# A change to a kernel

A Trainium2 kernel in raw Bass. Each change is traced through the code before it is run; then its result is given, and at the end why.

## The inputs

From the reference program:

~~~python
D_MODEL = 1024
BATCH = 1
SEQ = 256
DEPTH = 1
HEAD_DIM = 64
NSA_HEADS = 8
NSA_GROUPS = 2
NSA_REP = NSA_HEADS // NSA_GROUPS
CMP_BLOCK = 32
CMP_STRIDE = 16
CMP_HIDDEN = 256
SEL_BLOCK = 64
SEL_TOPK = 16
NSA_WINDOW = 512
NSA_QBLOCK = 128
SWA_HEADS = 8
SWA_KV_HEADS = 2
SWA_REP = SWA_HEADS // SWA_KV_HEADS
SWA_WINDOW = 128
SWA_QBLOCK = 128
D_FF = 4 * D_MODEL
NUM_BUCKETS = 32
MAX_DISTANCE = 1024
N_BIAS_HEADS = NSA_HEADS + SWA_HEADS
RMS_EPS = 1e-6
NSA_Q_DIM = NSA_HEADS * HEAD_DIM
NSA_KV_DIM = NSA_GROUPS * HEAD_DIM
SWA_Q_DIM = SWA_HEADS * HEAD_DIM
SWA_KV_DIM = SWA_KV_HEADS * HEAD_DIM
IN_SIZES = (NSA_Q_DIM,) + (NSA_KV_DIM,) * 6 + (3 * NSA_HEADS, SWA_Q_DIM, SWA_KV_DIM, SWA_KV_DIM, D_MODEL, D_MODEL)
IN_DIM = int(sum(IN_SIZES))
IN_OFFSETS = tuple(int(o) for o in np.cumsum(IN_SIZES)[:-1])
EPS = 1e-6
POOL_WINDOWS = (2, 4, 8, 16)
POOL_GROUPS = 4
POOL_WIDTH = D_MODEL // 2
POOL_GROUP_DIM = POOL_WIDTH // POOL_GROUPS
DN_HEADS = 8
CONV_WIDTH = 4
def setup_inputs(seed=0):
    out = dict(first_inputs(seed))
    for name, value in second_inputs(seed + 1).items():
        if name != "x":
            out[name + "_2"] = value
    return out
def setup_inputs(seed=0):
    import zlib
    import numpy as np
    out = dict(_drawn_inputs(seed))
    spreads = {}
    factors = {'attn_sinks': 6.288, 'dn_norm_w_2': 4.043, 'ffn_norm_w_2': 2.957}
    for name, (base, spread) in spreads.items():
        noise = np.random.default_rng([zlib.crc32(name.encode()), seed]).standard_normal(out[name].shape)
        drawn = base * np.exp(spread * noise) if base else spread * noise
        out[name] = jnp.asarray(drawn.astype(out[name].dtype))
    for name, factor in factors.items():
        out[name] = (out[name] * factor).astype(out[name].dtype)
    return out
~~~

## The kernel

This version passes the check below. Parts that the changes do not touch are left out, as marked.

~~~python
import math
import numpy as np
import concourse.bass as bass
from concourse import mybir
from concourse.alu_op_type import AluOpType as ALU
F32 = mybir.dt.float32
F32R = mybir.dt.float32r
U32 = mybir.dt.uint32
ACT = mybir.ActivationFunctionType
AX = mybir.AxisListType.X
P = 128
SEQ = 256
TT = SEQ // P
D = 1024
KC = D // P
HEADS = 8
HD = 64
CMP_BLOCK, CMP_STRIDE = 32, 16
N_CMP = (SEQ - CMP_BLOCK) // CMP_STRIDE + 1
D_FF = 4 * D
EPS = 1e-6
# ... lines 22 to 25 left out
CHUNK = 64
N_CHUNKS = SEQ // CHUNK
LEVELS = 6
UNITS = TT * HEADS
N_KEYS = 128
TOPK = 16
# ... lines 32 to 110 left out
def build(nc, x, consts, params, gains, weights, keys_in, expert_down, expert_up, out):
    offset = {}
    def sb(name, shape, dt=F32):
# ... lines 114 to 116 left out
        return nc.alloc_sbuf_tensor_at(name, shape, F32R, offset=offset[under] + 4 * lo)
    cst = sb("constants", [P, N_CONST])
    par = sb("parameters", [P, N_PARAM])
    ring = sb("weight_ring", [P, RING, SLAB])
    h_tok = sb("residual", [P, TT, D])
    uT = sb("normed_T", [P, KC, SEQ])
    gain_bc = sb("gain_rows", [P, 2, D])
    stat = sb("norm_stats", [P, 3, 8, 16])
    WORK = 30240
    work = sb("work", [P, WORK])
# ... lines 127 to 129 left out
    def C(name):
        lo, n = CONST[name]
        return cst[:, lo:lo + n]
# ... lines 133 to 135 left out
    def view(tensor, lo, *dims):
        n = int(np.prod(dims))
        names = [f"d{i}" for i in range(len(dims))]
        v = tensor[:, lo:lo + n]
        if len(dims) == 1:
            return v
        return v.rearrange(f"p ({' '.join(names)}) -> p {' '.join(names)}",
                           **{a: s for a, s in zip(names[1:], dims[1:])})
# ... lines 144 to 171 left out
    branch_out = view(work, 24576, TT, D)
    normed = view(work, 26624, TT, D)
# ... lines 174 to 181 left out
    sq_junk = work[:, 28672:28672 + 1024]
# ... lines 183 to 209 left out
    normed2 = view(work, 12384, TT, D)
    xn = view(work, 0, TT, D)
    q_peer = view(work, 2048, 16, SEQ)
    key_scores = view(work, 6144, UNITS, 2, N_KEYS)
# ... lines 214 to 220 stand in the diff
    cand = view(work, routing + 256, 16, 16)
    cand_left = view(work, routing + 512, 256)
# ... lines 223 to 264 left out
    def S(name):
        if name not in sems:
            sems[name] = nc.alloc_semaphore(name)
        return sems[name]
    bank_full = [nc.alloc_semaphore(f"bank{b}_full") for b in range(8)]
    bank_free = [nc.alloc_semaphore(f"bank{b}_free") for b in range(8)]
# ... lines 271 to 276 left out
    def full(eng, name, bank=0):
        b, n = filled[name, bank]
        eng.wait_ge(bank_full[b], n)
        return psum[:, b, :]
    def freeing(eng):
        def free(ins, name, bank=0):
            b, n = filled[name, bank]
            ins.then_inc(bank_free[b], 1)
            eng.wait_ge(bank_free[b], n)
        return free
    signalled = {}
    def landed(eng, name):
        signalled[name] = signalled.get(name, 0) + 1
        eng.wait_ge(S(name), signalled[name])
# ... lines 291 to 296 stand in the diff
    def half_views(h):
        n, name, cut = SPLIT_SLABS[h // 2]
        kcs = 4 if name == "mlp_out" else KC
        hi = w_hi[HI_PLACES[h]][:, :].rearrange("p (k n) -> p k n", k=KC if cut == "features" else kcs // 2)
        loaded, low = (t[:, n % RING, :].rearrange("p (k n) -> p k n", k=kcs) for t in (ring, w_lo))
        if cut == "features":
            part = slice((h % 2) * 256, (h % 2) * 256 + 256)
            return loaded[:, :, part], low[:, :, part], hi
        part = slice((h % 2) * kcs // 2, (h % 2 + 1) * kcs // 2)
        return loaded[:, part, :], low[:, part, :], hi
    def half_read(eng, h):
        n, name, cut = SPLIT_SLABS[h // 2]
        if name == "mlp_out":
            eng.wait_ge(S("mlp_out_half_read"), h - HIDDEN_HALF + 1)
# ... lines 311 to 315 left out
    with block as block:
        @block.tensor
        def _(pe):
            next_bank = [0]
            slab_n = [0]
            def open_bank(name, i=0):
                b = next_bank[0]
                next_bank[0] = (b + 1) % 8
                if fills[b]:
                    pe.wait_ge(bank_free[b], fills[b])
                fills[b] += 1
                filled[name, i] = (b, fills[b])
                return psum[:, b, :]
            def close_bank(ins, name, i=0):
                ins.then_inc(bank_full[filled[name, i][0]], 1)
# ... lines 331 to 335 left out
            def slab_read(name, i=0):
                slab_last.append(filled[name, i])
# ... lines 338 to 352 stand in the diff
                for i in range(n_banks):
                    ps = open_bank(name, i)
# ... lines 355 to 358 left out
                    close_bank(ins, name, i)
                slab_read(name, n_banks - 1)
# ... lines 361 to 385 left out
            def split_rows(name, src_hi, src_lo, width, bank=0):
                banks = [open_bank(name, bank + t) for t in range(TT)]
                for part in range(2):
                    hi, lo = take_half()
                    for t in range(TT):
                        tok = slice(t * P, (t + 1) * P)
                        for k in range(KC // 2):
                            c = part * KC // 2 + k
                            ins = three(banks[t][:, 0:width], src_hi[:, c, tok], src_lo[:, c, tok], hi[:, k, 0:width], lo[:, k, 0:width],
                                        c == 0, c == KC - 1)
                        if part:
# ... lines 397 to 404 stand in the diff
            pe.wait_ge(S("more_constants_loaded"), 16)
            pe.wait_ge(S("parameters_loaded"), 16)
            buckets = C("buckets").rearrange("p (a m) -> p a m", a=2)
            for table in range(2):
                for h in range(HEADS):
                    ps = open_bank(f"bias{table}", h)
                    col = table * HEADS + h
                    close_bank(mm(ps[:, 0:BIAS_ROW], PR("rel_bias")[0:33, col:col + 1].to_broadcast([33, P]),
# ... lines 413 to 415 left out
            def att_scores(n):
                br, t = ATT[n]
                width = (t + 1) * P
# ... lines 419 to 539 left out
            def token_major_out(name, src, ready, count):
                pe.wait_ge(ready, count)
                for half in range(2):
                    w = take_slab().rearrange("p (k n) -> p k n", k=KC)
                    for t in range(TT):
                        ps = open_bank(name, half * TT + t)
                        for k in range(KC):
                            ins = mm(ps[:, :], src[:, k, t * P:(t + 1) * P], w[:, k, :], k == 0, k == KC - 1)
                        close_bank(ins, name, half * TT + t)
                    slab_read(name, half * TT + TT - 1)
# ... lines 550 to 557 stand in the diff
                split_features(f"mlp_in{s}")
            for t in range(TT):
                for half in range(2):
                    open_bank("mlp_out", 2 * t + half)
# ... lines 562 to 571 stand in the diff
                            ins = three(psum[:, b, :], hidden_hi[:, f, tok], hidden_lo[:, f, tok], hi[:, k, cols], lo[:, k, cols],
                                        f == 0, f == 31)
                            if f == 31:
                                close_bank(ins, "mlp_out", 2 * t + half)
                if j < 15:
                    ins.then_inc(S("mlp_out_half_read"), 1)
                    if j % 2:
# ... lines 579 to 586 stand in the diff
                pe.wait_ge(S("squares_ready"), s + 1)
                for i in range(2):
                    ps = open_bank(f"ssq{s}", i)
                    for a in range(2):
                        ins = mm(ps[:, a * SEQ:(a + 1) * SEQ], C("ones"), square_buf[:, s % 2, 2 * i + a, :])
                    close_bank(ins, f"ssq{s}", i)
            for s in range(6):
                feature_major(f"qkv{s}", uT, KC)
                if s == 0:
                    ps = open_bank("beta_a")
# ... lines 597 to 692 left out
            for c in range(N_CHUNKS):
                t, r = c // 2, (c % 2) * CHUNK
                rows = slice(r, r + CHUNK)
                cols = slice(t * P + r, t * P + r + CHUNK)
# ... lines 697 to 724 left out
            for i in range(4):
                ps = open_bank("dn_T", i)
# ... lines 727 to 730 left out
                close_bank(ins, "dn_T", i)
            for i in range(4):
                drained(pe, "dn_T", i)
# ... lines 734 to 741 stand in the diff
                feature_major(f"query{s}", uT, KC)
                if s == 0:
# ... lines 744 to 746 left out
                for t in range(TT):
                    ps = open_bank(f"key_scores{s}", t)
# ... lines 749 to 751 left out
                    close_bank(ins, f"key_scores{s}", t)
# ... lines 753 to 755 left out
            def up_step(n, t, first=False, last=False):
                for i in range(TOPK):
                    s = i % UP_ROWS
                    pe.wait_ge(S("diag_ready"), n * TOPK + i + 1)
                    pe.wait_ge(up_in[s], 16 * ((n * TOPK + i) // UP_ROWS + 1))
                    for half in range(2):
                        ins = mm(psum[:, filled["y", 2 * t + half][0], :], diags[:, i % DIAGS, :], up_rows[s][:, half * 512:(half + 1) * 512],
                                 first and i == 0, last and i == TOPK - 1)
                    ins.then_inc(S("up_used"), 1)
            for n in range(UNITS):
                up_step(n, n % 2, first=n < TT, last=n >= UNITS - TT)
        @block.vector
        def _(dve):
            free = freeing(dve)
            chained = [0]
            V = nc.vector
            def settle(ins):
# ... lines 773 to 796 stand in the diff
                    ps = full(dve, name, i)
                    free(V.tensor_tensor(uT[:, 2 * i:2 * i + 2, :], ps.rearrange("p (a n) -> p a n", a=2),
                                         bc(g[:, 2 * i:2 * i + 2], [P, 2, SEQ], 2), ALU.mult), name, i)
            def drain_T_low(name, gain):
                g = PR(gain)
# ... lines 802 to 807 left out
                                                      in1=u_hi[:, c, :].bitcast(F32), op0=ALU.mult, op1=ALU.subtract)
                    free(last, name, i)
# ... lines 810 to 817 stand in the diff
                ps = full(dve, "mix_T", i)
                for a in range(2):
                    c = 2 * i + a
                    last = V.tensor_scalar(u_hi[:, c, :], ps[:, a * SEQ:(a + 1) * SEQ], g_mix[:, c:c + 1], None, ALU.mult)
                settle(last)
# ... lines 823 to 826 left out
                free(last, "mix_T", i)
            def att_softmax(n):
                br, t = ATT[n]
                width = (t + 1) * P
# ... lines 831 to 846 left out
            def att_combine(n):
# ... lines 848 to 858 left out
                dst = o_swa[:, t, :] if br == 2 else (o_nsa[:, t, :] if br == 0 else o_tmp)
# ... lines 860 to 864 left out
            def drain_cmp_in():
                for kv in range(2):
                    ps = full(dve, "cmp_kv", kv).rearrange("p (g m c l) -> p g m c l", g=2, c=8, l=2)
                    for lp in range(2):
                        rows = slice(lp * HD, (lp + 1) * HD)
                        for a in range(2):
                            for g in range(2):
                                dst = cmp_in[rows, kv, a * 8:(a + 1) * 8, g * 16:g * 16 + N_CMP]
# ... lines 873 to 928 left out
            for t in range(TT):
# ... lines 930 to 933 left out
                V.tensor_tensor(o_nsa[:, t, :], o_nsa[:, t, :], o_tmp, ALU.add).then_inc(S("o_nsa_ready"), 1)
# ... lines 935 to 943 left out
            for i in range(4):
# ... lines 945 to 947 left out
                c = slice(2 * i, 2 * i + 2)
                settle(V.tensor_tensor(mixed_T[:, c, :], mixed_T[:, c, :], gate_a[:, c, :], ALU.add))
                settle(V.tensor_copy(mixed_hi[:, c, :], mixed_T[:, c, :]))
# ... lines 951 to 970 stand in the diff
                    f = 4 * s + 2 * i
                    drained(dve, f"mlp_in{s}", i)
                    hid = hidden[:, f:f + 2, :]
                    settle(V.tensor_tensor(hid, hid, hid, ALU.mult))
                    settle(V.tensor_copy(hidden_hi[:, f:f + 2, :], hid))
# ... lines 976 to 984 stand in the diff
            def conv(s):
                for i in range(2):
                    drained(dve, f"qkv{s}", i)
                for j in range(CONV_TAPS):
                    for a in range(4):
                        c = 4 * s + a
                        src = pre[:, c, j:j + SEQ]
                        if j == 0:
                            last = V.tensor_scalar(post[:, c, :], src, cw[:, c, 0:1], None, ALU.mult)
                        else:
                            last = V.scalar_tensor_tensor(out=post[:, c, :], in0=src, scalar=cw[:, c, j:j + 1], in1=post[:, c, :],
                                                          op0=ALU.mult, op1=ALU.add)
# ... lines 997 to 1129 left out
            for n in range(2):
                u = slice(8 * n, 8 * n + 8)
                sq = X[:, u, :]
                settle(V.tensor_tensor(sq, o_tok[:, u, :], o_tok[:, u, :], ALU.mult))
                settle(V.reduce_sum(stat[:, 0, 5, 8 * n:8 * n + 8], sq, AX))
            V.tensor_scalar(stat[:, 1, 5, :], stat[:, 0, 5, :], 1.0 / P, EPS, ALU.mult, ALU.add).then_inc(S("variance_ready"), 1)
            landed(dve, "variance_ready")
            for i in range(4):
                if i == 0:
                    drained(dve, "gate2_a0", 1)
# ... lines 1140 to 1146 stand in the diff
            drained(dve, "z0", 1)
            drained(dve, "z1", 1)
# ... lines 1149 to 1154 left out
            for i in range(4):
# ... lines 1156 to 1159 left out
                last = V.tensor_tensor(mixed2_T[:, 2 * i:2 * i + 2, :], mixed2_T[:, 2 * i:2 * i + 2, :], gate_b2[:, 2 * i:2 * i + 2, :], ALU.add)
            last.then_inc(S("mixed2_ready"), 1)
            landed(dve, "mixed2_ready")
            for half in range(2):
                for t in range(TT):
                    i = half * TT + t
                    ps = full(dve, "mix_out", i)
                    hcol = h_tok[:, t, half * 512:(half + 1) * 512]
# ... lines 1168 to 1175 stand in the diff
                    chain(V.max(top_v[:, half, 0:8], values))
                    chain(V.match_replace(left[:, half, :], top_v[:, half, 0:8], values, -3e38))
                    chain(V.max(top_v[:, half, 8:16], left[:, half, :]))
                    V.max_index(top_i[:, half, 0:8], top_v[:, half, 0:8], values)
                    chain(V.max_index(top_i[:, half, 8:16], top_v[:, half, 8:16], left[:, half, :]))
                V.tensor_copy(top_f, top_i)
                chain(V.tensor_tensor(cand, bc(top_v[:, 0, :], [P, 16, 16], 2), bc(top_v[:, 1, :], [P, 16, 16], 1), ALU.add))
# ... lines 1183 to 1201 left out
            class Chain:
                def __init__(self, sem, base):
                    self.sem, self.base, self.n = sem, base, 0
                def __call__(self, ins):
                    self.n += 1
                    ins.then_inc(self.sem, 1)
                    dve.wait_ge(self.sem, self.base + self.n)
# ... lines 1209 to 1215 left out
            def do_dots(n):
                t, par = n % TT, n % UNIT_BUFS
                for i in range(TOPK):
                    s = i % DOWN_ROWS
                    dve.wait_ge(down_in[s], 16 * ((n * TOPK + i) // DOWN_ROWS + 1))
                    if i >= 1:
                        dve.wait_ge(S("dots_done"), n * TOPK + i)
                    V.tensor_tensor_reduce(out=dot_junk, in0=xn[:, t, :], in1=down_rows[:, s, :], scale=1.0, scalar=0.0,
                                           op0=ALU.mult, op1=ALU.add, accum_out=dots[:, par, i:i + 1]).then_inc(S("dots_done"), 1)
                    landed(dve, "dots_done")
            def do_coefs(n):
# ... lines 1227 to 1232 left out
                if n >= UNIT_BUFS:
                    dve.wait_ge(S("diag_ready"), (n - UNIT_BUFS + 1) * TOPK)
# ... lines 1235 to 1237 left out
            for n in range(UNITS):
                if n + 1 < UNITS:
# ... lines 1240 to 1253 stand in the diff
            A = nc.scalar
            def copy(out_, in_, scale=1.0):
                return A.activation(out_, in_, ACT.Copy, scale=scale)
            act.dma_start(cst[:, 0:FIRST_CONST], consts[:, 0:FIRST_CONST]).then_inc(S("constants_loaded"), 16)
            act.dma_start(par[:, :], params).then_inc(S("parameters_loaded"), 16)
            act.dma_start(cst[:, FIRST_CONST:], consts[:, FIRST_CONST:]).then_inc(S("more_constants_loaded"), 16)
            def weight_high(h):
# ... lines 1261 to 1266 left out
                copy(high, loaded).then_inc(S("weight_hi_ready"), 1)
            def drain_T_high(name, gain):
# ... lines 1269 to 1279 left out
            scale = float(HD) ** -0.5
# ... lines 1281 to 1300 left out
            for t in range(TT):
                ps = full(act, "v_att", t)
                A.activation(nsa_gate[:, t, :, :].rearrange("p h b -> p (h b)"), ps[:, 384:408], ACT.Sigmoid).then_inc(S("nsa_gate_ready"), 1)
# ... lines 1304 to 1307 left out
            def att_exp(n):
                br, t = ATT[n]
                width = (t + 1) * P
# ... lines 1311 to 1322 left out
            def drain_gate(name, dst, s, func=ACT.Sigmoid):
# ... lines 1324 to 1358 left out
            for kv in range(2):
                act.wait_ge(S("cmp_pre_ready"), kv + 1)
                a = cmp_act[:, kv, :, :].rearrange("p a b -> p (a b)")
                A.activation(a, a, ACT.Gelu_apprx_tanh).then_inc(S("cmp_act_ready"), 1)
# ... lines 1363 to 1368 left out
            A.activation(a, a, ACT.Exp).then_inc(S("cmp_exp_ready"), 1)
            landed(act, "cmp_exp_ready")
            for i in range(2):
                ps = full(act, "o_swa_T", i)
                free(copy(o_swa_T[:, 2 * i:2 * i + 2, :].rearrange("p a n -> p (a n)"), ps), "o_swa_T", i)
            ps = full(act, "cmp_pT")
            free(copy(cmp_pT.rearrange("p t n -> p (t n)"), ps[:, 0:256]), "cmp_pT")
            weight_high(18)
            weight_high(19)
            for i in range(2):
                ps = full(act, "o_nsa_T", i)
                free(copy(o_nsa_T[:, 2 * i:2 * i + 2, :].rearrange("p a n -> p (a n)"), ps), "o_nsa_T", i)
            weight_high(20)
            weight_high(21)
# ... lines 1383 to 1393 stand in the diff
                ps = full(act, f"mlp_in{j // 2}", j % 2)
                free(A.activation(hidden[:, 2 * j:2 * j + 2, :].rearrange("p a n -> p (a n)"), ps, ACT.Relu), f"mlp_in{j // 2}", j % 2)
                weight_high(MLP_HALF + 3 + j)
            for h in range(HIDDEN_HALF + 3, SPLIT_HALVES):
# ... lines 1398 to 1406 stand in the diff
                    c = 4 * s + 2 * i
                    free(copy(pre[:, c:c + 2, 3:3 + SEQ], ps.rearrange("p (a n) -> p a n", a=2)), f"qkv{s}", i)
            def silu(s):
                act.wait_ge(S("conv_ready"), s + 1)
                a = post[:, 4 * s:4 * s + 4, :].rearrange("p a n -> p (a n)")
                A.activation(a, a, ACT.Silu).then_inc(S("silu_ready"), 1)
# ... lines 1413 to 1428 left out
            A.activation(a_exp, a_abs, ACT.Exp).then_inc(S("a_exp_done"), 1)
# ... lines 1430 to 1432 left out
            A.activation(a_ln, a_exp, ACT.Ln, bias=1.0).then_inc(S("softplus_ready"), 1)
# ... lines 1434 to 1455 left out
            A.activation(k_dec, k_dec, ACT.Exp).then_inc(S("e_factors_ready"), 1)
            landed(act, "e_factors_ready")
            full(act, "pool", 1)
            for G in range(4):
                ps = full(act, "decay_rows", G)
                A.activation(eR[:, 4 * G:4 * G + 4, :].rearrange("p a n -> p (a n)"), ps, ACT.Exp).then_inc(S("decay_rows_copied"), 1)
# ... lines 1462 to 1466 left out
                A.activation(a, a, ACT.Exp).then_inc(S("decay_ready"), 1)
# ... lines 1468 to 1482 left out
            for G in range(4):
                u = slice(4 * G, 4 * G + 4)
                ps = full(act, "u", G)
                free(copy(v_tok[:, u, :].rearrange("p a n -> p (a n)"), ps), "u", G)
                ps = full(act, "wT", G)
                free(copy(XT[:, u, :].rearrange("p a n -> p (a n)"), ps), "wT", G)
            drain_gate("gate2_b1", gate_b2, 1)
            for c in range(N_CHUNKS):
                t, r = c // 2, (c % 2) * CHUNK
                rows = slice(r, r + CHUNK)
                for hg in range(2):
# ... lines 1494 to 1499 stand in the diff
            scores_by_head = key_scores.rearrange("p (h t) a n -> p h t (a n)", t=TT)
            def drain_query(s):
                for i in range(2):
                    ps = full(act, f"query{s}", i)
                    free(copy(q_peer[:, 4 * s + 2 * i:4 * s + 2 * i + 2, :].rearrange("p a n -> p (a n)"), ps), f"query{s}", i)
                for t in range(TT):
                    ps = full(act, f"key_scores{s}", t)
                    free(copy(scores_by_head[:, 2 * s:2 * s + 2, t, :], ps.rearrange("p (h n) -> p h n", h=2)), f"key_scores{s}", t)
            def gate_exp(n):
                par = n % UNIT_BUFS
                act.wait_ge(S("routed"), n + 1)
                A.activation(gate_e[:, par, :], gate_e[:, par, :], ACT.Exp, accum_out=gate_s[:, par, 0:1]).then_inc(S("gate_exp_ready"), 1)
                landed(act, "gate_exp_ready")
            def gelu(n):
                par = n % UNIT_BUFS
                act.wait_ge(S("dots_done"), (n + 1) * TOPK)
                A.activation(acts[:, par, :], dots[:, par, :], ACT.Gelu).then_inc(S("gelu_ready"), 1)
                landed(act, "gelu_ready")
            def diagonals(n):
                par = n % UNIT_BUFS
                act.wait_ge(S("coef_ready"), n + 1)
                for i in range(TOPK):
                    if n or i >= DIAGS:
                        act.wait_ge(S("up_used"), n * TOPK + i - DIAGS + 1)
                    A.activation(diags[:, i % DIAGS, :], C("ident"), ACT.Copy, scale=coef[:, par, i:i + 1]).then_inc(S("diag_ready"), 1)
# ... lines 1525 to 1532 left out
            for n in range(UNITS):
                if n + 2 < UNITS:
                    gate_exp(n + 2)
                if n + 1 < UNITS:
                    gelu(n + 1)
                diagonals(n)
        @block.gpsimd
# ... lines 1540 to 1550 stand in the diff
                loaded, low, high = half_views(h)
                G_.tensor_tensor(low, loaded, high.bitcast(F32), ALU.subtract).then_inc(S("weight_lo_ready"), 1)
                landed(pool, "weight_lo_ready")
# ... lines 1554 to 1565 stand in the diff
                    full(pool, f"ssq{s - 2}", 1)
                a = post[:, 4 * s:4 * s + 4, :]
                G_.tensor_tensor(square_buf[:, s % 2, :, :], a, a, ALU.mult).then_inc(S("squares_ready"), 1)
                landed(pool, "squares_ready")
            for G in range(4):
                t, h0 = G // 2, (G % 2) * 4
                u = slice(4 * G, 4 * G + 4)
                pool.wait_ge(S("decay_ready"), G + 1)
                G_.tensor_tensor(Dm[:, u, :], Dm[:, u, :], bc(C("strict_neg"), [P, 4, P], 1), ALU.mult).then_inc(S("strict_done"), 1)
                landed(pool, "strict_done")
                pool.wait_ge(S("strict_done"), G + 1)
                G_.tensor_tensor(Dm[:, u, :], Dm[:, u, :], bc(beta[:, t, h0:h0 + 4], [P, 4, P], 2), ALU.mult)
                G_.tensor_tensor(DTm[:, u, :], DTm[:, u, :], bc(C("tri"), [P, 4, P], 1), ALU.mult).then_inc(S("masked_decay_ready"), 1)
                landed(pool, "masked_decay_ready")
            levels = C("levels").rearrange("p (k n) -> p k n", k=LEVELS)
            for k in range(LEVELS):
                for G in range(4):
# ... lines 1583 to 1589 left out
                        else:
                            full(pool, f"P{k2}", G2)
# ... lines 1592 to 1599 stand in the diff
            def down(n, i):
                if i == 0:
                    pool.wait_ge(S("routed"), n + 1)
                if n or i >= DOWN_ROWS:
                    pool.wait_ge(S("dots_done"), n * TOPK + i - DOWN_ROWS + 1)
                gather(expert_down, down_rows[:, i % DOWN_ROWS, :], expert[:, n % UNIT_BUFS, i:i + 1], down_in[i % DOWN_ROWS])
            def up(n, i):
                if n or i >= UP_ROWS:
                    pool.wait_ge(S("up_used"), n * TOPK + i - UP_ROWS + 1)
                gather(expert_up, up_rows[i % UP_ROWS], expert[:, n % UNIT_BUFS, i:i + 1], up_in[i % UP_ROWS])
            for n in range(AHEAD):
                for i in range(TOPK):
                    down(n, i)
            for n in range(UNITS):
                for i in range(TOPK):
                    if (n, i) == (0, 4):
                        full(pool, "key_scores3", 1)
# ... lines 1617 to 1623 stand in the diff
            for n in range(N_SLABS):
                if n == N_SLABS - 2:
                    b, v = filled["mix_out", 3]
                    sp.wait_ge(bank_full[b], v)
                    sp.dma_start(keys, keys_in.rearrange("p (a n) -> p a n", n=N_KEYS)).then_inc(S("keys_loaded"), 16)
                if n >= RING:
                    b, v = slab_last[n - RING]
                    if b == "mlp":
                        sp.wait_ge(S("mlp_out_half_read"), v)
                    else:
                        sp.wait_ge(bank_full[b], v)
                sp.dma_start(ring[:, n % RING, :], weights[n]).then_inc(slab_in[n % RING], 16)
# ... lines 1636 to 1646 stand in the diff
    def slab(w, k=KC):
        w = np.pad(w, ((0, 0), (0, SLAB // k - w.shape[1])))
# ... lines 1649 to 1668 left out
    cols = [k0, k0 + 512, q0, q0 + 512, v0, v0 + 512, 0, z0, z0 + 512, ga0, ga0 + 512, gb0, gb0 + 512]
# ... lines 1670 to 1717 left out
~~~

## The check

Each version is built for the chip and then run in the instruction-level simulator with its race detector on. The run must end, and the outputs must be finite and agree with the reference within bounds. A version can fail by a data race, a semaphore race, a deadlock, NaN or inf, wrong values, a read of memory that it has not written, or a refusal by the build. The simulator fills memory that was never written with NaN and refuses most reads of bytes that still belong to an earlier tile. The race detector takes semaphore waits and drains, with what follows from them, as order. Queue order serves between TensorE's matmuls and transposes, except in the row-tile case below; on another engine it does not order a compute instruction's write after an earlier compute instruction's read, whatever the distance. It also counts as data races, when nothing orders them, two engines on one PSUM bank and 32-partition quadrant, reads included; two matmuls from different row tiles of one tiling mode into one bank and quadrant; and two Pool instructions in which different Q7 cores both read or both write the same 16 partitions, the cores being counted from each operand's start partition. A wait on an engine's compute instruction covers its earlier compute instructions. Most reads of SBUF or PSUM bytes last written under another tensor's name are refused, padding included.

## Change 1, to the kernel above

~~~diff
--- before.py
+++ after.py
@@ -214,7 +214,7 @@
     up_rows = [view(work, 10240 + s * D, D) for s in range(4)] + [view(work, 2048 + s * D, D) for s in range(4)]
     keys = view(work, 14336, 16, N_KEYS)
     dot_junk = view(work, 16384, D)
-    normed3 = view(work, 2048, TT, D)
+    result = view(work, 20480, TT, D)
     routing = 17408
     down_rows = view(work, 20480, DOWN_ROWS, D)
     left = view(work, routing, 2, N_KEYS)
@@ -291,6 +291,10 @@
     def drained(eng, name, bank=0):
         b, n = filled[name, bank]
         eng.wait_ge(bank_free[b], n)
+    RSTDS = [(0, None), (1, 0), (1, 1), (2, 0), (2, 1), (3, 0), (3, 1), (4, 0), (4, 1), (5, None), (6, 0), (6, 1), (7, 0), (7, 1)]
+    SQUARES = {(1, 0): 3, (1, 1): 4, (2, 0): 5, (2, 1): 6, (3, 0): 8, (3, 1): 10, (4, 0): 11, (4, 1): 12, (6, 0): 15, (6, 1): 16}
+    def rstd_done(eng, n, t=None):
+        eng.wait_ge(S("rstd_ready"), RSTDS.index((n, t)) + 1)
     ATT = ((0, 1), (1, 1), (2, 1), (0, 0), (1, 0), (2, 0))
     def att_banks(t):
         return 4 if t else 2
@@ -338,15 +342,18 @@
             def mm(o, l, r, start=True, stop=True):
                 return nc.tensor.matmul(o, l, r, start=start, stop=stop)
             ident = C("ident")
-            def transposes(name, src, n_banks=4):
-                for i in range(n_banks):
-                    ps = open_bank(name, i)
-                    for a in range(2):
-                        for t in range(TT):
+            def transposes(name, src, n_banks=4, norm=None):
+                banks = [open_bank(name, i) for i in range(n_banks)]
+                for t in range(TT):
+                    if norm is not None:
+                        pe.wait_ge(S("normed_ready"), TT * norm + t + 1)
+                    for i in range(n_banks):
+                        for a in range(2):
                             c = 2 * i + a
-                            ins = nc.tensor.transpose(ps[:, a * SEQ + t * P:a * SEQ + (t + 1) * P],
+                            ins = nc.tensor.transpose(banks[i][:, a * SEQ + t * P:a * SEQ + (t + 1) * P],
                                                       src[:, t, c * P:(c + 1) * P], ident)
-                    close_bank(ins, name, i)
+                        if t == TT - 1:
+                            close_bank(ins, name, i)
             def feature_major(name, moving, kcs, groups=4, last=True):
                 w = take_slab().rearrange("p (k n) -> p k n", k=kcs)
                 n_banks = (groups + 1) // 2
@@ -397,8 +404,7 @@
                             close_bank(ins, name, bank + t)
                 slab_read(name, bank + 1)
             pe.wait_ge(S("constants_loaded"), 16)
-            pe.wait_ge(S("normed_ready"), 1)
-            transposes("mix_T", normed)
+            transposes("mix_T", normed, norm=0)
             for i in range(4):
                 drained(pe, "mix_T", i)
             split_features("q_nsa")
@@ -550,8 +556,7 @@
             pe.wait_ge(S("mixed_ready"), 1)
             for half in range(2):
                 split_rows("w_out", mixed_hi, mixed_lo, 512, half * TT)
-            pe.wait_ge(S("normed_ready"), 2)
-            transposes("mlp_T", normed)
+            transposes("mlp_T", normed, norm=1)
             for i in range(4):
                 drained(pe, "mlp_T", i)
             for s in range(8):
@@ -562,10 +567,10 @@
             for j in range(16):
                 hi, lo = take_half()
                 pe.wait_ge(S("hidden_ready"), j + 1)
-                for k in range(2):
-                    f = 2 * j + k
-                    for t in range(TT):
-                        tok = slice(t * P, (t + 1) * P)
+                for t in range(TT):
+                    tok = slice(t * P, (t + 1) * P)
+                    for k in range(2):
+                        f = 2 * j + k
                         for half in range(2):
                             b = filled["mlp_out", 2 * t + half][0]
                             cols = slice(half * 512, (half + 1) * 512)
@@ -579,8 +584,7 @@
                         slab_last.append(("mlp", j + 1))
                 else:
                     slab_read("mlp_out", 3)
-            pe.wait_ge(S("normed_ready"), 3)
-            transposes("mix2_T", normed2)
+            transposes("mix2_T", normed2, norm=2)
             for i in range(4):
                 drained(pe, "mix2_T", i)
             def square_sums(s):
@@ -734,8 +738,7 @@
             feature_major("dn_up0", dn_T, KC)
             feature_major("dn_up1", dn_T, KC)
             token_major_out("mix_out", mixed2_T, S("mixed2_ready"), 1)
-            pe.wait_ge(S("normed_ready"), 4)
-            transposes("ffn_T", xn)
+            transposes("ffn_T", xn, norm=3)
             for i in range(4):
                 drained(pe, "ffn_T", i)
             for s in range(4):
@@ -773,24 +776,32 @@
                 chained[0] += 1
                 ins.then_inc(S("vector_chain"), 1)
                 dve.wait_ge(S("vector_chain"), chained[0])
-            def normalise(n, width, src, dst, gain=None):
-                for t in range(TT):
-                    last = V.tensor_tensor_reduce(out=sq_scratch(n), in0=src[:, t, :], in1=src[:, t, :], scale=1.0, scalar=0.0,
-                                                  op0=ALU.mult, op1=ALU.add, accum_out=stat[:, 0, n, t:t + 1])
-                    settle(last)
-                V.tensor_scalar(stat[:, 1, n, 0:TT], stat[:, 0, n, 0:TT], 1.0 / width, EPS, ALU.mult, ALU.add)\
-                    .then_inc(S("variance_ready"), 1)
+            def mean_squares(n, src, tiles, scratch):
+                for t in tiles:
+                    settle(V.tensor_tensor_reduce(out=scratch, in0=src[:, t, :], in1=src[:, t, :], scale=1.0, scalar=0.0,
+                                                  op0=ALU.mult, op1=ALU.add, accum_out=stat[:, 0, n, t:t + 1]))
+                cols = slice(tiles[0], tiles[-1] + 1)
+                V.tensor_scalar(stat[:, 1, n, cols], stat[:, 0, n, cols], 1.0 / D, EPS, ALU.mult, ALU.add).then_inc(S("variance_ready"), 1)
                 landed(dve, "variance_ready")
-                dve.wait_ge(S("rstd_ready"), n + 1)
-                for t in range(TT):
-                    r = stat[:, 2, n, t:t + 1]
-                    if gain is None:
-                        last = V.tensor_scalar(dst[:, t, :], src[:, t, :], r, None, ALU.mult)
-                    else:
-                        last = V.scalar_tensor_tensor(out=dst[:, t, :], in0=src[:, t, :], scalar=r, in1=gain, op0=ALU.mult, op1=ALU.mult)
-                return last
-            def sq_scratch(n):
-                return dot_junk if n >= 6 else (work[:, 28256:29280] if n == 4 else sq_junk)
+            def scaled(n, t, src, dst, gain=None, sem="normed_ready"):
+                r = stat[:, 2, n, t:t + 1]
+                if gain is None:
+                    ins = V.tensor_scalar(dst[:, t, :], src[:, t, :], r, None, ALU.mult)
+                else:
+                    ins = V.scalar_tensor_tensor(out=dst[:, t, :], in0=src[:, t, :], scalar=r, in1=gain, op0=ALU.mult, op1=ALU.mult)
+                ins.then_inc(S(sem), 1)
+                landed(dve, sem)
+            def branch_gain(name, bank, t, half, gain):
+                cols = slice(half * 512, (half + 1) * 512)
+                ps = full(dve, name, bank)
+                dve.wait_ge(S("norm_squares"), (6 if name == "mlp_out" else 0) + bank + 1)
+                settle(V.tensor_tensor(branch_out[:, t, cols], ps, gain[:, cols], ALU.mult))
+            def add_branch(n, name, banks, t):
+                rstd_done(dve, n, t)
+                for half in range(2):
+                    cols = slice(half * 512, (half + 1) * 512)
+                    free(V.scalar_tensor_tensor(out=h_tok[:, t, cols], in0=branch_out[:, t, cols], scalar=stat[:, 2, n, t:t + 1],
+                                                in1=h_tok[:, t, cols], op0=ALU.mult, op1=ALU.add), name, banks[half])
             def drain_T(name, gain):
                 g = PR(gain)
                 for i in range(4):
@@ -810,8 +821,10 @@
             V.memset(cmp_act.rearrange("p a b c -> p (a b c)"), 0.0).then_inc(S("cmp_act_zero"), 1)
             landed(dve, "cmp_act_zero")
             dve.wait_ge(S("x_loaded"), 16)
-            normalise(0, D, h_tok, normed).then_inc(S("normed_ready"), 1)
-            landed(dve, "normed_ready")
+            mean_squares(0, h_tok, range(TT), sq_junk)
+            rstd_done(dve, 0)
+            for t in range(TT):
+                scaled(0, t, h_tok, normed)
             dve.wait_ge(S("parameters_loaded"), 16)
             g_mix = PR("g_mix")
             for i in range(4):
@@ -951,20 +964,15 @@
                 last = V.tensor_tensor(mixed_lo[:, c, :], mixed_T[:, c, :], mixed_hi[:, c, :].bitcast(F32), ALU.subtract)
             last.then_inc(S("mixed_ready"), 1)
             landed(dve, "mixed_ready")
-            def residual_norm(n, name, gain):
-                for i in range(4):
-                    drained(dve, name, i)
-                last = normalise(n, D, branch_out, branch_out, gain)
-                settle(last)
-                for t in range(TT):
-                    last = V.tensor_tensor(h_tok[:, t, :], h_tok[:, t, :], branch_out[:, t, :], ALU.add)
-                last.then_inc(S("residual_updated"), 1)
-                landed(dve, "residual_updated")
-                dve.wait_ge(S("residual_updated"), 1 if name == "w_out" else 2)
             dve.wait_ge(S("gains_loaded"), 16)
-            residual_norm(1, "w_out", gain_bc[:, 0, :])
-            normalise(2, D, h_tok, normed).then_inc(S("normed_ready"), 1)
-            landed(dve, "normed_ready")
+            branch_gain("w_out", 0, 0, 0, gain_bc[:, 0, :])
+            branch_gain("w_out", 1, 1, 0, gain_bc[:, 0, :])
+            for t in range(TT):
+                branch_gain("w_out", 2 + t, t, 1, gain_bc[:, 0, :])
+                add_branch(1, "w_out", (t, 2 + t), t)
+            for t in range(TT):
+                rstd_done(dve, 2, t)
+                scaled(2, t, h_tok, normed)
             drain_T_low("mlp_T", "g_mlp")
             for s in range(8):
                 for i in range(2):
@@ -976,9 +984,13 @@
                     V.tensor_tensor(hidden_lo[:, f:f + 2, :], hid, hidden_hi[:, f:f + 2, :].bitcast(F32), ALU.subtract)\
                         .then_inc(S("hidden_ready"), 1)
                     landed(dve, "hidden_ready")
-            residual_norm(3, "mlp_out", gain_bc[:, 1, :])
-            normalise(4, D, h_tok, normed2).then_inc(S("normed_ready"), 1)
-            landed(dve, "normed_ready")
+            for t in range(TT):
+                for half in range(2):
+                    branch_gain("mlp_out", 2 * t + half, t, half, gain_bc[:, 1, :])
+                add_branch(3, "mlp_out", (2 * t, 2 * t + 1), t)
+            for t in range(TT):
+                rstd_done(dve, 4, t)
+                scaled(4, t, h_tok, normed2)
             settle(V.memset(pre[:, :, 0:3], 0.0))
             drain_T("mix2_T", "g_mix2")
             cw = PR("conv_w").rearrange("p (c j) -> p c j", j=CONV_TAPS)
@@ -1140,7 +1152,7 @@
                     drained(dve, "gate2_a1", 1)
                 ps = full(dve, "pool_up", i).rearrange("p (a n) -> p a n", a=2)
                 free(V.tensor_tensor(mixed2_T[:, 2 * i:2 * i + 2, :], ps, gate_a2[:, 2 * i:2 * i + 2, :], ALU.mult), "pool_up", i)
-            dve.wait_ge(S("rstd_ready"), 6)
+            rstd_done(dve, 5)
             V.tensor_tensor(o_tok[:, :, :], o_tok[:, :, :], bc(stat[:, 2, 5, :], [P, UNITS, P], 2), ALU.mult)\
                 .then_inc(S("o_normed_ready"), 1)
             landed(dve, "o_normed_ready")
@@ -1168,8 +1180,9 @@
                     free(V.tensor_tensor(hcol, ps, hcol, ALU.add), "mix_out", i)
                     drained(dve, "mix_out", i)
             dve.wait_ge(S("gains_loaded"), 32)
-            normalise(6, D, h_tok, xn, gain_bc[:, 0, :]).then_inc(S("normed_ready"), 1)
-            landed(dve, "normed_ready")
+            for t in range(TT):
+                rstd_done(dve, 6, t)
+                scaled(6, t, h_tok, xn, gain_bc[:, 0, :])
             def route(n, par, chain):
                 for half in range(2):
                     values = key_scores[:, n, half, :]
@@ -1240,14 +1253,15 @@
                     do_route(n + 1)
                 do_dots(n)
                 do_coefs(n)
-            dve.wait_ge(S("up_used"), UNITS * TOPK)
-            for t in range(TT):
+            for t in range(TT):
+                dve.wait_ge(S("up_used"), (UNITS - TT + t + 1) * TOPK)
                 for half in range(2):
                     cols = slice(half * 512, (half + 1) * 512)
                     last = V.tensor_tensor(h_tok[:, t, cols], psum[:, filled["y", 2 * t + half][0], :], h_tok[:, t, cols], ALU.add)
-            settle(last)
-            normalise(7, D, h_tok, normed3, gain_bc[:, 1, :]).then_inc(S("result_ready"), 1)
-            landed(dve, "result_ready")
+                settle(last)
+                mean_squares(7, h_tok, (t,), dot_junk)
+                rstd_done(dve, 7, t)
+                scaled(7, t, h_tok, result, gain_bc[:, 1, :], "result_ready")
         @block.scalar
         def _(act):
             free = freeing(act)
@@ -1383,11 +1397,19 @@
             act.wait_ge(S("mixed_ready"), 1)
             weight_high(22)
             weight_high(23)
+            def squares(n, part, src):
+                A.activation(sq_junk[:, 0:src.shape[1]], src, ACT.Square, scale=D ** -0.5,
+                             accum_out=stat[:, 0, n, part:part + 1]).then_inc(S("norm_squares"), 1)
+                landed(act, "norm_squares")
+            def residual_squares(n, name, banks):
+                for t in range(TT):
+                    for b in banks[t]:
+                        drained(act, name, b)
+                    squares(n, t, h_tok[:, t, :])
             for half in range(2):
                 for t in range(TT):
-                    i = half * TT + t
-                    ps = full(act, "w_out", i)
-                    free(copy(branch_out[:, t, half * 512:(half + 1) * 512], ps), "w_out", i)
+                    squares(1, 2 * t + half, full(act, "w_out", half * TT + t))
+            residual_squares(2, "w_out", ((0, 2), (1, 3)))
             weight_high(24)
             drain_T_high("mlp_T", "g_mlp")
             for j in range(16):
@@ -1398,9 +1420,8 @@
                 weight_high(h)
             for t in range(TT):
                 for half in range(2):
-                    i = 2 * t + half
-                    ps = full(act, "mlp_out", i)
-                    free(copy(branch_out[:, t, half * 512:(half + 1) * 512], ps), "mlp_out", i)
+                    squares(3, 2 * t + half, full(act, "mlp_out", 2 * t + half))
+            residual_squares(4, "mlp_out", ((0, 1), (2, 3)))
             def drain_qkv(s):
                 for i in range(2):
                     ps = full(act, f"qkv{s}", i)
@@ -1494,6 +1515,12 @@
                     ps = full(act, f"o{c}", hg)
                     u = slice(t * HEADS + hg * 4, t * HEADS + hg * 4 + 4)
                     free(copy(o_tok[rows, u, :].rearrange("p a n -> p (a n)"), ps[rows, :]), f"o{c}", hg)
+            for half in range(2):
+                for t in range(TT):
+                    drained(act, "mix_out", half * TT + t)
+                    A.activation(work[:, 29280:29792], h_tok[:, t, half * 512:(half + 1) * 512], ACT.Square, scale=D ** -0.5,
+                                 accum_out=stat[:, 0, 6, 2 * t + half:2 * t + half + 1]).then_inc(S("norm_squares"), 1)
+                    landed(act, "norm_squares")
             for i in range(4):
                 ps = full(act, "ffn_T", i)
                 free(copy(uT[:, 2 * i:2 * i + 2, :].rearrange("p a n -> p (a n)"), ps), "ffn_T", i)
@@ -1540,11 +1567,25 @@
         def _(pool):
             free = freeing(pool)
             G_ = nc.gpsimd
-            def rstd(n, width=TT):
-                pool.wait_ge(S("variance_ready"), n + 1)
-                G_.tensor_tensor(stat[:, 2, n, 0:width], stat[:, 1, n, 0:width], C("neg_half")[:, 0:width], ALU.pow)\
+            def rstd(n, t=None, width=TT):
+                cols = slice(0, width) if t is None else slice(t, t + 1)
+                if (n, t) in SQUARES:
+                    pool.wait_ge(S("norm_squares"), SQUARES[n, t])
+                    sums = stat[:, 0, n, :]
+                    mean = sums[:, cols]
+                    if n in (1, 3, 6):
+                        mean = stat[:, 1, n, 2 + t:3 + t]
+                        G_.tensor_tensor(mean, sums[:, 2 * t:2 * t + 1], sums[:, 2 * t + 1:2 * t + 2], ALU.add).then_inc(S("mean_parts"), 1)
+                        landed(pool, "mean_parts")
+                    G_.tensor_tensor(stat[:, 1, n, cols], mean, C("eps"), ALU.add).then_inc(S("mean_parts"), 1)
+                    landed(pool, "mean_parts")
+                else:
+                    variances[0] += 1
+                    pool.wait_ge(S("variance_ready"), variances[0])
+                G_.tensor_tensor(stat[:, 2, n, cols], stat[:, 1, n, cols], C("neg_half")[:, 0:cols.stop - cols.start], ALU.pow)\
                     .then_inc(S("rstd_ready"), 1)
                 landed(pool, "rstd_ready")
+            variances = [0]
             pool.wait_ge(S("constants_loaded"), 16)
             def weight_low(h):
                 pool.wait_ge(S("weight_hi_ready"), h + 1)
@@ -1554,12 +1595,14 @@
             rstd(0)
             for h in range(MLP_HALF + 2):
                 weight_low(h)
-            rstd(1)
-            rstd(2)
+            for n in (1, 2):
+                for t in range(TT):
+                    rstd(n, t)
             for h in range(MLP_HALF + 2, SPLIT_HALVES):
                 weight_low(h)
-            rstd(3)
-            rstd(4)
+            for n in (3, 4):
+                for t in range(TT):
+                    rstd(n, t)
             for s in range(4):
                 pool.wait_ge(S("silu_ready"), s + 1)
                 if s >= 2:
@@ -1592,8 +1635,9 @@
                     G_.tensor_tensor(level_L[:, n % 2, :, :], Dm[:, 4 * G:4 * G + 4, :], bc(levels[:, k, :], [P, 4, P], 1), ALU.mult)\
                         .then_inc(S("level_L_ready"), 1)
                     landed(pool, "level_L_ready")
-            rstd(5, 16)
-            rstd(6)
+            rstd(5, width=16)
+            for t in range(TT):
+                rstd(6, t)
             def gather(table, dst, index, sem):
                 G_.indirect_dma_start(out=dst, out_offset=None, in_=table,
                                       in_offset=bass.IndirectOffsetOnAxis(ap=index, axis=0)).then_inc(sem, 16)
@@ -1617,7 +1661,8 @@
                     up(n, i)
                     if n + AHEAD < UNITS:
                         down(n + AHEAD, i)
-            rstd(7)
+            for t in range(TT):
+                rstd(7, t)
         @block.sync
         def _(sp):
             sp.dma_start(h_tok[:, :, :], x.rearrange("(t p) d -> p t d", p=P)).then_inc(S("x_loaded"), 16)
@@ -1636,11 +1681,12 @@
                 if n == 3:
                     sp.dma_start(gain_bc[:, :, :], gains[0:2].unsqueeze(0).to_broadcast([P, 2, D])).then_inc(S("gains_loaded"), 16)
                 if n == 40:
-                    sp.wait_ge(S("residual_updated"), 2)
+                    drained(sp, "mlp_out", 3)
                     sp.dma_start(gain_bc[:, :, :], gains[2:4].unsqueeze(0).to_broadcast([P, 2, D])).then_inc(S("gains_loaded"), 16)
-            sp.wait_ge(S("result_ready"), 1)
-            sp.dma_start(out.rearrange("(t p) d -> p t d", p=P), normed3).then_inc(S("result_stored"), 16)
-            sp.wait_ge(S("result_stored"), 16)
+            for t in range(TT):
+                sp.wait_ge(S("result_ready"), t + 1)
+                sp.dma_start(out[t * P:(t + 1) * P, :], result[:, t, :]).then_inc(S("result_stored"), 16)
+            sp.wait_ge(S("result_stored"), 16 * TT)
 def lay_out(a):
     w1 = a["w_in"][0]
     w2 = a["w_in_2"][0]
~~~

### Trace

1. Hunks in order.
   - `result` replaces `normed3`: work 20480..22528 instead of 2048..4096.
   - `RSTDS`, `SQUARES` and `rstd_done` give thresholds on `rstd_ready` and `norm_squares`.
   - `transposes` opens its banks first, then runs t outermost with waits on `normed_ready`.
   - `mlp_out` swaps its t and k loops.
   - DVE: `normalise` and `residual_norm` become `mean_squares`, `scaled`, `branch_gain` and `add_branch`. The end runs tile by tile.
   - ACT: `squares` and `residual_squares` write `sq_junk` and `stat`; the mix_out squares write work 29280..29792.
   - Pool: `rstd` per tile, with `C("eps")` and `mean_parts`.
   - SP: `drained(sp, "mlp_out", 3)` and two output DMAs.

2. Do Pool's calls match `RSTDS`? They run rstd(0), (1,0), (1,1), (2,0), (2,1), then 3 and 4 likewise, `rstd(5, width=16)`, (6,0), (6,1), (7,0), (7,1). That is the list, 14 entries, so `rstd_done(dve, 5)` waits for 10. The variance path is taken by 0, 5, (7,0) and (7,1), with counts 1 to 4. DVE raises `variance_ready` in `mean_squares(0)`, in the head norm, and twice in `mean_squares(7, ...)`. The counts agree.

3. Do the `SQUARES` numbers match ACT?
   - w_out runs half outer, t inner: 1 = (h0,t0), 2 = (h0,t1), 3 = (h1,t0), 4 = (h1,t1). Tile 0 is whole at 3 and tile 1 at 4.
   - `residual_squares(2)` gives 5 and 6.
   - mlp_out gives 7, 8 for t0 and 9, 10 for t1; then 11 and 12.
   - mix_out gives 13 (h0,t0), 14 (h0,t1), 15 (h1,t0), 16.
   
   All ten entries match. The partial sums go to column `2 * t + half`, and Pool adds columns 2t and 2t+1.

4. Can ACT and DVE meet in one PSUM bank? ACT reads w_out bank i in square i+1. `branch_gain` waits `norm_squares` for bank+1, or 6+bank+1 for mlp_out: bank 0 waits 7, bank 3 waits 10. So DVE reads each bank only after ACT finished with it. While ACT reads bank 1, DVE may read bank 0, a different bank. The Trainium skill's PSUM page names bank and quadrant as the collision unit, so this is clean. PE reopens a bank after `bank_free`, raised by `add_branch`, which follows both reads.

5. Is a bank freed once? `add_branch(1, "w_out", (t, 2 + t), t)` frees 0,2 then 1,3; for mlp_out `(2 * t, 2 * t + 1)` frees 0,1 then 2,3. One increment each, and `free` waits for it, so the h_tok writes have landed as well.

6. Does a cycle arise around w_out? ACT makes all four squares before any `drained`. Pool then runs rstd(1,0), DVE adds tile 0, ACT makes square 5 and Pool can run (2,0). DVE runs both `add_branch` calls before `rstd_done(dve, 2, t)`; they need only (1,0) and (1,1). Pool's (1,1) comes before (2,0) and needs square 4 only. Before them Pool runs `weight_low` for h below MLP_HALF+2. `weight_high(MLP_HALF + 3 + j)` begins after `weight_high(24)`, which makes MLP_HALF 22, and 23 was written before the squares. No cycle. The mlp_out chain has the same shape.

7. Do the banks opened early in `transposes` wait on something later? mlp_T takes the four banks after w_out's four. Their last users precede w_out and their drains do not depend on mlp_T. mix2_T follows mlp_out's four, so it takes those of the last mlp_in slabs, drained before the hidden work. ffn_T follows mix_out's four in the same way. A bank's last transpose has a=1, t=1 and carries `bank_full`; its earlier ones are ahead of it on the TensorE queue. Nothing accumulates, so the tile order does not alter data.

8. Are the PE thresholds on `normed_ready` right? `scaled` raises it for n=0, 2, 4, 6, twice each: totals 2, 4, 6, 8. PE waits `TT * norm + t + 1`: 1,2 then 3,4 then 5,6 then 7,8. Good.

9. h_tok: `add_branch` writes tile 0 while ACT may still be squaring bank 3, which does not read h_tok. `residual_squares` reads a tile after both its halves are drained. `add_branch(3)` rewrites h_tok after DVE waited for at least square 7, past ACT's reads 5 and 6. In the mix_out loop DVE frees and drains each half before ACT reads it, and the next DVE write is at the end, after rstd 6.

10. `sq_junk`, work 28672..29696, is now written by ACT from the first closed w_out bank on, while PE may still read the operands of the other banks. Do mixed_hi, mixed_lo or the split-weight places overlap it? Their views are in lines left out, so nothing printed shows an overlap. hidden, hidden_hi and hidden_lo are each 32 x 256, though their places too are left out. Between ACT's own writes, `landed(act, "norm_squares")` gives order. Earlier DVE use is covered by `act.wait_ge(S("mixed_ready"), 1)`.

11. Work 29280..29792 in the mix_out squares: ACT waits for DVE's drain of mix_out, by which time the delta-rule work DVE depended on is done. PE may still read mixed2_T, whose 2048 words cannot start at 29280 in a buffer of 30240. Its exact place is left out.

12. `branch_out` changes writer from ACT to DVE. DVE writes a half after `norm_squares`, so ACT's earlier accesses are covered. `settle` orders it before `add_branch` reads it. The arithmetic r * (ps * gain) + h equals the old form; `scale=D ** -0.5` inside Square yields x*x/D, and eps is added on Pool before the power.

13. `C("eps")` is a new printed use and `CONST` is in left-out lines; the diff adds no constant, so the name should exist already, with width 1. Is it loaded? Should it sit in the second DMA, Pool reaches it after `norm_squares`, which follows PE's `bank_full`, which follows `pe.wait_ge(S("more_constants_loaded"), 16)`. Ordered either way. Pool operands are SBUF only: `stat` and constants. Successive Pool steps wait through `landed(pool, "mean_parts")`.

14. The end: `up_used` thresholds are (16-2+0+1)*16 = 240 and 256. Unit 14 is the last for t=0, unit 15 for t=1. At 240 DVE reads y banks 0,1 while PE writes 2,3: different banks. `result` at 20480 overlaps `down_rows`, not `up_rows`, so unit 15's matmuls are undisturbed. Every down gather was awaited by `down_in` in `do_dots` and every dot by `dots_done`, so no DMA or read is open there. `dot_junk` at 16384 is DVE's own and settled. Old `normed3` at 2048 would have overlapped `up_rows[4]`; the move avoids that.

15. SP: `drained(sp, "mlp_out", 3)` is the last DVE step that depends on gain rows 0 and 1, so the reload cannot overtake a read. `scaled(6, ...)` still follows `gains_loaded` 32. The two output DMAs each follow their `result_ready` count, and only the full 32 is awaited on `result_stored`.

16. mlp_out order: for j=15 the banks close at f=31 in order 0,1,2,3, and the last `ins` closes bank 3, which `slab_read("mlp_out", 3)` names. For j below 15 the last `ins` is still the last reader of the half.

17. Nothing printed fails. The riskiest new access is ACT's early write of `sq_junk` during w_out, whose neighbours are left out; its printed order comes from `mixed_ready` and `landed`. The riskiest access printed in full is the shared PSUM read, closed by the `norm_squares` wait in `branch_gain`. A pass is forecast, a data race over scratch being the remaining risk.

Verdict before the run: it passes the check (chance of passing: 80 in 100).

### Result

The version passed the check.

## Why change 1 passed

A near version failed with a data race:

~~~text
RaceCondition: Single-core race (core 0)
READ(constants) without proper synchronization with prior op WRITE(constants) that updates constants_loaded to 16, but this READ only waited on constants_loaded >= 0. The prior op is SDMA packets on HWDGE queue of Activation (qActDynamicHW) engines 0,1,2,3,4,5,6,7,8,9,10,11,12,13,14,15 (#0 on engine 0).
Prior Instruction I-8422 : ACT DMACopy out=[dt.float32@constants_set:[[2350, 128], [1, 144]]] in=[dt.float32@constants_dram_set:[[2350, 128], [1, 144]]] queue=qActDynamicHW mode=Copy oob_is_err=True cce_op=AluOpType.bypass single_packet=False ant_dge_precooked=True  update:S[constants_loaded]+=16
[cut]
~~~

From that version to this one:

~~~diff
--- before.py
+++ after.py
@@ -795,4 +795,5 @@
                 cols = slice(half * 512, (half + 1) * 512)
                 ps = full(dve, name, bank)
+                dve.wait_ge(S("norm_squares"), (6 if name == "mlp_out" else 0) + bank + 1)
                 settle(V.tensor_tensor(branch_out[:, t, cols], ps, gain[:, cols], ALU.mult))
             def add_branch(n, name, banks, t):
@@ -1518,5 +1519,5 @@
                 for t in range(TT):
                     drained(act, "mix_out", half * TT + t)
-                    A.activation(dot_junk[:, 0:512], h_tok[:, t, half * 512:(half + 1) * 512], ACT.Square, scale=D ** -0.5,
+                    A.activation(work[:, 29280:29792], h_tok[:, t, half * 512:(half + 1) * 512], ACT.Square, scale=D ** -0.5,
                                  accum_out=stat[:, 0, 6, 2 * t + half:2 * t + half + 1]).then_inc(S("norm_squares"), 1)
                     landed(act, "norm_squares")
@@ -1586,4 +1587,5 @@
                 landed(pool, "rstd_ready")
             variances = [0]
+            pool.wait_ge(S("constants_loaded"), 16)
             def weight_low(h):
                 pool.wait_ge(S("weight_hi_ready"), h + 1)
~~~

The Pool `pow` in `rstd` reads `C("neg_half")` from `constants`, which an Activation-queue DMA fills. For `rstd(0)` the only other printed wait is on `variance_ready`. DVE raises that after `x_loaded`, and none of its printed waits before then concerns the constants. What orders the read is `pool.wait_ge(S("constants_loaded"), 16)`, kept before `rstd(0)`; 16 is the full DMA increment, which the Trainium skill's DMA page requires before data counts as landed.

The near version lacked this line. Its message names a read of `constants` that "only waited on constants_loaded >= 0" against the Activation DMA writing 144 columns. The reading instruction is cut; it is likely the `pow` of `rstd(0)`. The rule comes from the message: a read of what a DMA writes is ordered by a wait for the full count on that DMA's semaphore, or by a wait on something ordered after such a wait.

The near version differs in two other lines, which its message does not reach. The `norm_squares` wait in `branch_gain` keeps DVE off a PSUM bank that ACT is still squaring; the stated check counts two engines reading one bank and quadrant as a race, and the PSUM page measured that collision on trn2. Moving the squares' scratch from `dot_junk` to `work[:, 29280:29792]` concerns views left out. The effect of either alone is not run.

The trace in hindsight. Step 4 decided the PSUM risk by the `norm_squares` wait, and steps 2, 3 and 8 recount correctly: 14 `rstd_ready` entries, 16 squares, eight `normed_ready` increments. Step 13 asked about `C("eps")` but not about `C("neg_half")` in `rstd(0)`, so it never named the `constants_loaded` wait that the near version shows to be decisive.

Steps 10 and 11 rested on left-out views. Step 11's "cannot start at 29280" does not exclude a view that starts lower and covers those words. Steps 7 and 13 also leaned on left-out code: the banks of `split_features` and the width of `eps`. The pass settles these doubts for the simulator only.

To carry over. When a helper on one engine is rewritten around DMA-loaded constants, check that this engine's first read of them, here `neg_half` in `rstd(0)`, still follows a wait on the load's semaphore or on something ordered after it.
